# A change to a kernel

A Trainium2 kernel in Tile. Each change is traced through the code before it is run; then its result is given, and at the end why.

## The inputs

From the reference program:

~~~python
D_MODEL = 1024
BATCH = 1
SEQ = 256
DEPTH = 1
M_HEADS = 4
M_HEAD_DIM = D_MODEL // (2 * M_HEADS)
M_CHUNK = 64
CONV_W = 4
A_HEADS = 8
A_KV_GROUPS = 2
A_HPG = A_HEADS // A_KV_GROUPS
A_HEAD_DIM = D_MODEL // (2 * A_HEADS)
CMP_BLOCK = 32
CMP_STRIDE = 16
SEL_BLOCK = 64
SEL_TOP_N = 16
WINDOW = 512
Q_BLOCK = 128
FORCED_BONUS = 1e3
NUM_BUCKETS = 32
MAX_DISTANCE = 128
N_EXPERTS = 32
TOP_K = 4
D_EXPERT = D_MODEL
SWIGLU_LIMIT = 7.0
SWIGLU_ALPHA = 1.702
EXPERT_ROWS = 128
EPS = 1e-6
D_MIX = M_HEADS * M_HEAD_DIM + A_HEADS * A_HEAD_DIM
SPLIT_SIZES = (
    M_HEADS * M_HEAD_DIM,
    M_HEADS * M_HEAD_DIM,
    M_HEADS * M_HEAD_DIM,
    M_HEADS * M_HEAD_DIM,
    M_HEADS,
    M_HEADS,
    A_HEADS * A_HEAD_DIM,
    A_KV_GROUPS * A_HEAD_DIM,
    A_KV_GROUPS * A_HEAD_DIM,
    A_KV_GROUPS * A_HEAD_DIM,
    A_KV_GROUPS * A_HEAD_DIM,
    A_KV_GROUPS * A_HEAD_DIM,
    A_KV_GROUPS * A_HEAD_DIM,
    A_HEADS * 3,
)
D_IN = sum(SPLIT_SIZES)
DEPTH_2 = 2
def setup_inputs(seed=0):
    out = dict(first_inputs(seed))
    for name, value in second_inputs(seed + 1).items():
        if name != "x":
            out[name + "_2"] = value
    return out
def setup_inputs(seed=0):
    import zlib
    import numpy as np
    out = dict(_drawn_inputs(seed))
    spreads = {}
    factors = {'g_post_ffn': 3.16,
     'pos_cmp_k': 8.0,
     'b_router': 3.717,
     'b_up': 8.0,
     'b_down': 8.0,
     'q_norm_g_2': 8.0,
     'k_norm_g_2': 7.055,
     'lambda_q1_2': 3.279,
     'subln_g_2': 4.251,
     'b_rg_2': 8.0,
     'b_ig_2': 8.0,
     'rec_norm_g_2': 3.858,
     'norm_ffn_g_2': 3.72}
    for name, (base, spread) in spreads.items():
        noise = np.random.default_rng([zlib.crc32(name.encode()), seed]).standard_normal(out[name].shape)
        drawn = base * np.exp(spread * noise) if base else spread * noise
        out[name] = __import__('jax').numpy.asarray(drawn.astype(out[name].dtype))
    for name, factor in factors.items():
        out[name] = (out[name] * factor).astype(out[name].dtype)
    return out
~~~

## The kernel

This version passes the check below. Parts that the changes do not touch are left out, as marked.

~~~python
import math
from contextlib import ExitStack
import numpy as np
import concourse.bass as bass
import concourse.tile as tile
from concourse import mybir
F32 = mybir.dt.float32
F32R = mybir.dt.float32r
BF16 = mybir.dt.bfloat16
I32 = mybir.dt.int32
AF = mybir.ActivationFunctionType
ALU = mybir.AluOpType
AX = mybir.AxisListType
PSUM = bass.MemoryType.PSUM
DRAM = bass.MemoryType.DRAM
P = 128
T1 = 256
D = 1024
KT = 8
NE = 32
EPS = 1e-6
NEG = -1.0e30
NMETA = 16
T2 = T1 + NMETA
DFF = 2816
NW = 4
NWX = 1
# ... lines 28 to 38 stand in the diff
CO = {}
_o = 0
for _n, _w in COLS:
    CO[_n] = (_o, _w)
    _o += _w
NCOL = _o
CONST = [("cos", T2), ("sin", T2), ("rot", 128)]
KO = {}
_o = 0
for _n, _w in CONST:
    KO[_n] = (_o, _w)
    _o += _w
NCONST = _o
def _bucket(n):
    n = np.maximum(n, 0)
    nf = np.maximum(n, 1).astype(np.float32)
    large = 16 + (np.log(nf / np.float32(16)) / np.float32(math.log(128 / 16)) * np.float32(16)).astype(np.int32)
    large = np.minimum(large, 31)
    return np.where(n < 16, n, large)
def _shape_constants():
    k = np.zeros((P, NCONST), np.float32)
    def put(name, a):
        o, w = KO[name]
        k[: a.shape[0], o : o + w] = a
    inv = np.float32(500000.0) ** (-np.arange(0, 16, 2, dtype=np.float32) / np.float32(16))
    ang = np.arange(T2, dtype=np.float32)[:, None] * inv[None, :]
    cos = np.ones((P, T2), np.float32)
    sin = np.zeros((P, T2), np.float32)
    rot = np.zeros((P, P), np.float32)
# ... lines 68 to 75 left out
    put("cos", cos)
    put("sin", sin)
    put("rot", rot)
# ... lines 79 to 84 left out
def _tiles(w, n):
    kk, cc = w.shape[0] // P, w.shape[1] // P
    return _lay(w.reshape(kk, P, cc // n, n, P).transpose(2, 1, 3, 0, 4).reshape(cc // n, P, n * kk * P))
def _col(v):
    return v.reshape(-1, P).T
def host_layout(i):
    i = {k: np.asarray(v) for k, v in i.items()}
    o = {}
    x = i["x"][0]
    o["x"] = _lay(x.reshape(2, P, D).transpose(1, 0, 2))
    o["xT"] = _lay(x.T.reshape(KT, P, T1).transpose(1, 0, 2))
    o["kc"] = _shape_constants()
    cols = np.zeros((P, NCOL), np.float32)
# ... lines 98 to 104 stand in the diff
    put("g_pre_mix", _col(i["g_pre_mix"][0]))
    put("conv", i["conv_qk"][0].reshape(4, 8, P).transpose(2, 1, 0).reshape(P, 32))
    put("bi", i["b_gates"][0][:4, None])
    put("bf", i["b_gates"][0][4:, None])
    put("posk", i["pos_cmp_k"][0].reshape(16, P).T)
    put("posv", i["pos_cmp_v"][0].reshape(16, P).T)
    for l in range(2):
        put("norm_mix", _col(i["norm_mix_g_2"][l]), 8 * l)
        put("norm_ffn", _col(i["norm_ffn_g_2"][l]), 8 * l)
        put("qg", np.concatenate([i["q_norm_g_2"][l]] * 2)[:, None], l)
        put("kg", np.concatenate([i["k_norm_g_2"][l]] * 2)[:, None], l)
        put("subg", i["subln_g_2"][l][:, None], l)
        put("conv2", i["conv_w_2"][l].reshape(4, 4, P).transpose(2, 1, 0).reshape(P, 16), 16 * l)
        put("conv2b", _col(i["conv_b_2"][l]), 4 * l)
        put("brg", _col(i["b_rg_2"][l]), 4 * l)
        put("big", _col(i["b_ig_2"][l]), 4 * l)
        put("lru", _col(i["lru_L_2"][l]), 4 * l)
        put("recg", _col(i["rec_norm_g_2"][l]), 4 * l)
        for n, nm in enumerate(("lambda_q1_2", "lambda_k1_2", "lambda_q2_2", "lambda_k2_2")):
            put("lam", i[nm][l][:, None], 4 * l + n)
# ... lines 125 to 131 left out
    ig = np.concatenate([w[:, 2048:2052], np.zeros((D, 28), np.float32), w[:, 2052:2056]], 1)
# ... lines 133 to 136 left out
    oh = np.zeros((32, 384), np.float32)
    oh[_bucket(255 - np.arange(256)), np.arange(256)] = 1.0
    o["relb"] = np.concatenate([oh, i["rel_bias"]], 1)
    o["grow"] = _lay(np.concatenate([i["g_post_mix"], i["g_pre_ffn"], i["g_post_ffn"]], 0))
# ... lines 141 to 144 left out
    wup = i["w_up"][0].reshape(NE, 2, 4, P, 2, 1024).transpose(0, 4, 1, 3, 2, 5).reshape(NE, 4, P, 4096)
    wdn = i["w_down"][0].reshape(NE, 2, 4, P, 1024).transpose(0, 1, 3, 2, 4).reshape(NE, 2, P, 4096)
# ... lines 147 to 154 left out
    for l in range(2):
# ... lines 156 to 159 left out
        gu.append(_tiles(np.concatenate(parts, 1), 4))
# ... lines 161 to 165 left out
class Kernel:
# ... lines 167 to 170 left out
    def ps(self, name, w=512):
        return self.pp.tile([P, 512], F32, name=name, tag="ps")
    def rsqrt(self, pool, x, shape, name):
# ... lines 174 to 178 left out
        for _ in range(3):
# ... lines 180 to 198 left out
    def col(self, name, i=0, n=None):
        o, w = CO[name]
        return self.cols[:, o + i : o + i + (1 if n is None else n)]
    def build(self):
        tc, nc, d = self.tc, self.nc, self.d
        with ExitStack() as st:
# ... lines 205 to 212 left out
            with ExitStack() as s1:
                self.wx = s1.enter_context(tc.tile_pool(name="wx", bufs=NWX, side="right"))
                self.pb1 = s1.enter_context(tc.tile_pool(name="b1", bufs=1, side="right"))
# ... lines 216 to 220 left out
                with tc.tile_pool(name="post", bufs=1, reuse_waits="tile") as pm:
                    self.after_moe(pm)
            self.block2()
    def constants(self):
        nc, d, kp = self.nc, self.d, self.kp
        self.hT2 = kp.tile([P, KT, T2], F32, name="hT2")
        self.xT = self.hT2[:, :, 0:T1]
        nc.sync.dma_start(self.xT, d["xT"])
        self.cols = kp.tile([P, NCOL], F32, name="cols")
        nc.scalar.dma_start(self.cols, d["cols"])
        self.relb = self.pc.tile([32, 392], F32, name="relb")
        nc.gpsimd.dma_start(self.relb, d["relb"])
        self.bada = self.pb1.tile([12, 512], F32, name="bada")
        nc.scalar.dma_start(self.bada, d["bada"])
        self.ident = kp.tile([P, P], F32, name="ident")
        nc.gpsimd.memset(self.ident, 0.0)
        nc.gpsimd.affine_select(self.ident, self.ident, pattern=[[-1, P]], compare_op=ALU.not_equal,
# ... lines 238 to 244 stand in the diff
        done = i = 0
        for it in items:
            if callable(it):
                it()
                continue
            while done < min(len(prods), i + 1 + lead):
                src, _, eng = prods[done]
                src = src()
                n = src.shape[-1]
                hi = ph.tile([P, 128 * nk], F32R, name=f"wh{self.npc}", tag="whi")
                lo = ph.tile([P, 128 * nk], F32R, name=f"wl{self.npc}", tag="wlo")
                self.npc += 1
                self.split(hi[:, :n], lo[:, :n], src, eng)
                parts[done] = (hi, lo)
# ... lines 259 to 261 left out
    def lin_f(self, key, off, nk, xs, then, eng=None, m=P, step=8):
        nc = self.nc
        S = {}
        def prod(k0, k1):
            def f(hi, lo):
                if k0 == 0:
                    S["po"] = self.ps(f"ps_lin{self.nlin}")
                    self.nlin += 1
                po = S["po"]
                xh, xl = xs()
                nn = xh[0].shape[-1]
                for k in range(k0, k1):
                    a = slice((k - k0) * m, (k - k0) * m + m)
                    nc.tensor.matmul(po[:m, :nn], hi[:, a], xh[k], start=(k == 0), stop=False)
                    nc.tensor.matmul(po[:m, :nn], hi[:, a], xl[k], start=False, stop=False)
                    nc.tensor.matmul(po[:m, :nn], lo[:, a], xh[k], start=False, stop=(k == nk - 1))
# ... lines 278 to 282 left out
    def lin_t(self, key, off, n, xs, then, eng=None, order=tuple(range(KT))):
        nc = self.nc
        S = {}
        def prod(k0):
            first, last = k0 == order[0], k0 == order[-1]
            def f(hi, lo):
                if first:
                    S["po"] = [self.ps(f"ps_lin{self.nlin}_{tt}") for tt in range(2)]
                    self.nlin += 1
                xh, xl = xs()
                for tt in range(2):
                    po = S["po"][tt][:, :n]
                    t = slice(tt * P, tt * P + P)
                    nc.tensor.matmul(po, xh[k0][:, t], hi[:, :n], start=first, stop=False)
                    nc.tensor.matmul(po, xh[k0][:, t], lo[:, :n], start=False, stop=False)
                    nc.tensor.matmul(po, xl[k0][:, t], hi[:, :n], start=False, stop=last)
# ... lines 299 to 301 left out
        return [((lambda k0=k0: self.ld[key][:, off + k0 * n : off + k0 * n + n]), prod(k0), eng) for k0 in order]
    def mixer(self):
        tc, nc, d = self.tc, self.nc, self.d
        sa, sx = ExitStack(), ExitStack()
        pa = self.pa = sa.enter_context(tc.tile_pool(name="pa", bufs=1))
        self.pr = sa.enter_context(tc.tile_pool(name="prt", bufs=1))
        sm = ExitStack()
        self.pc = sm.enter_context(tc.tile_pool(name="pmod", bufs=1))
# ... lines 310 to 314 left out
        for nm, n in (("win", 0), ("win", 1), ("wcmp", None), ("wada", 4), ("win", 2), ("win", 3), ("wada", 5), ("wada", 6),
                      ("wint", 1), ("wada", 7), ("wint", 0), ("wada", 8), ("wada", 9), ("wada", 10), ("wada", 11),
                      ("wout", 0), ("wout", 1)):
            ld[nm, n] = self.load_w(d[nm] if n is None else d[nm][n], f"{nm}{n}")
        t8 = lambda nm, tag, dt: self.pb1.tile([P, KT, T1], dt, name=nm, tag=tag)
# ... lines 320 to 322 left out
        self.wr = self.pr.tile([P, KT, NE], F32, name="wr")
        nc.gpsimd.dma_start(self.wr.rearrange("p a b -> p (a b)"), d["wr"])
        self.br = self.pr.tile([P, NE], F32, name="br")
        nc.gpsimd.dma_start(self.br, d["br"].to_broadcast([P, NE]))
        self.modulate(self.pc)
        sm.close()
        ph = sa.enter_context(tc.tile_pool(name="wsplit1", bufs=LEAD1 + 1, reuse_waits="tile"))
# ... lines 330 to 334 left out
    def modulate(self, pc):
        tc, nc, d, pa = self.tc, self.nc, self.d, self.pa
        xT, bt = self.xT, self.bt
        sel = self.selm = pa.tile([P, 12], F32, name="selm")
        nc.gpsimd.memset(sel, 0.0)
        for j in range(4):
            nc.gpsimd.affine_select(sel, sel, pattern=[[-1, 12]], compare_op=ALU.not_equal, fill=1.0, base=-32 * j,
# ... lines 342 to 344 left out
        th = pc.tile([P, 8], F32, name="th")
        nc.scalar.activation(th, self.col("c", 0, 8), AF.Tanh, scale=0.5)
        nc.vector.tensor_scalar(th, th, 0.5, 0.5, op0=ALU.mult, op1=ALU.add)
        nc.vector.tensor_tensor(sc[:, 31:287:32], th, self.col("c", 0, 8), op=ALU.mult)
        pss = self.ps("ps_ss")
        for k in range(KT):
            sq = pc.tile([P, T1], F32, name=f"sq{k}", tag="sq", bufs=2)
            nc.scalar.activation(sq, xT[:, k], AF.Square)
            nc.tensor.matmul(pss[:, :T1], self.ones, sq, start=(k == 0), stop=(k == KT - 1))
        pt = self.ps("ps_tb")
        nc.tensor.matmul(pt[:8, :384], self.relb[:, 384:392], self.relb[:, 0:384], start=True, stop=True)
        strip = pc.tile([8, 384], F32, name="strip")
        nc.vector.tensor_copy(strip, pt[:8, :384])
# ... lines 358 to 365 left out
        nc.gpsimd.affine_select(flip, flip, pattern=[[1, P]], compare_op=ALU.not_equal,
                                fill=1.0, base=-(P - 1), channel_multiplier=1)
# ... lines 368 to 372 left out
        rb = self.rstd(pc, pss[:, :T1], [P, T1], D, "rx")
        nc.vector.tensor_tensor(xT, xT, rb.unsqueeze(1).to_broadcast([P, KT, T1]), op=ALU.mult)
        modc = pc.tile([P, 16], F32, name="modc")
        a1 = pc.tile([P, 8], F32, name="a1")
        for n in (0, 2, 1, 3):
            pm = self.ps(f"ps_mod{n}")
            self.mod_part(pm, n, 0, True, True)
            part = pc.tile([P, 512], F32, name=f"part{n}", tag="part", bufs=2)
            nc.scalar.copy(part, pm)
# ... lines 382 to 389 left out
            q = slice(4 * (n - 2), 4 * (n - 2) + 4)
            m = modc[:, 8 * (n - 2) : 8 * (n - 2) + 8]
            nc.vector.tensor_copy(m, pmc[:, 0:8])
            nc.vector.scalar_tensor_tensor(a1[:, q], m[:, 4:8], 1.0, self.col("g_pre_mix", 4 * (n - 2), 4),
# ... lines 394 to 399 left out
        def flips():
            for q in range(4):
# ... lines 402 to 404 left out
                nc.scalar.copy(bt[:, 2 * q : 2 * q + 2, :].rearrange("p a b -> p (a b)"), pf)
        self.flips = flips
        self.dbg("hT", xT)
    def mod_part(self, pm, n, row, first, last):
        nc = self.nc
        w = self.ld["wada", n]
        for k in range(KT):
            j = k % 4
            o = 31 + 32 * k - row
            nc.tensor.matmul(pm[32 * j : 32 * j + 32, :], self.sc[:, o : o + 32], w[:, k * 512 : k * 512 + 512],
                             start=(first and k < 4), stop=False)
        if last:
            b = self.ident[0:12, n : n + 32] if row == 0 else self.ident[0:12, 0:32]
            for j in range(4):
                c = slice(j * P, j * P + P)
                nc.tensor.matmul(pm[32 * j : 32 * j + 32, c], b, self.bada[:, c], start=False, stop=True)
    def mixer_items(self, sx):
# ... lines 422 to 424 left out
        t = lambda nm, shape, dt=F32: pa.tile(shape, dt, name=nm)
        tx = lambda nm, shape, tag=None, bufs=1: px.tile(shape, F32, name=nm, tag=tag or nm, bufs=bufs)
        xs = lambda: ([self.hhi[:, k] for k in range(KT)], [self.hlo[:, k] for k in range(KT)])
        mneg = tx("mneg", [P, 384])
        nc.gpsimd.memset(mneg, 0.0)
        for a, b in ((0, 128), (256, 384)):
            nc.gpsimd.affine_select(mneg[:, a:b], mneg[:, a:b], pattern=[[1, P]], compare_op=ALU.is_ge,
                                    fill=NEG, base=0, channel_multiplier=-1)
# ... lines 433 to 451 left out
            nc.vector.tensor_scalar(fv, fv, self.col("bf")[0:4], None, op0=ALU.add)
# ... lines 453 to 459 left out
            nc.vector.scalar_tensor_tensor(av, po[0:4], self.col("bi")[0:4], fc, op0=ALU.add, op1=ALU.subtract)
# ... lines 461 to 491 left out
        def compress(n):
            def f():
                w = ld["wcmp", None]
                pc = self.ps(f"ps_cmp{n}")
# ... lines 496 to 514 left out
        def values_c2():
# ... lines 516 to 519 left out
            nc.gpsimd.affine_select(vblk, vblk, pattern=[[-16, 8], [0, 64]], compare_op=ALU.is_ge, fill=0.0,
                                    base=0, channel_multiplier=1)
            nc.gpsimd.affine_select(vblk, vblk, pattern=[[16, 8], [0, 64]], compare_op=ALU.is_ge, fill=0.0,
                                    base=15, channel_multiplier=-1)
# ... lines 524 to 585 left out
        def turn(h):
            def f():
                e = B["e", h]
                pr = B["pr", h] = tx(f"pr{h}", [P, 2, 384], "pr", 2)
                for b in range(2):
                    pt = self.ps(f"ps_t{h}{b}")
# ... lines 592 to 686 left out
                    B["pm"] = self.ps("ps_modr")
                self.mod_part(B["pm"], n, n, n == 4, n == 11)
            return f
        def rows():
            pm = B["pms"] = self.pr.tile([P, 512], F32, name="pms", tag="pms")
# ... lines 692 to 701 left out
            nc.vector.scalar_tensor_tensor(a, m[:, 8:16], 1.0, self.col("g_pre_ffn", 0, 8), op0=ALU.add, op1=ALU.mult)
            self.wr2 = self.pr.tile([P, KT, NE], F32, name="wr2")
            nc.vector.tensor_tensor(self.wr2, self.wr, a.unsqueeze(2).to_broadcast([P, KT, NE]), op=ALU.mult)
        def rows2():
            pc = self.ps("ps_rc")
            for k in range(KT):
                nc.tensor.matmul(pc[:, 0:NE], B["modc2"][:, k : k + 1].to_broadcast([P, P]), self.wr[:, k],
                                 start=(k == 0), stop=(k == KT - 1))
            nc.vector.tensor_tensor(self.br, pc[:, 0:NE], self.br, op=ALU.add)
        def row2(n):
            def f():
                pm = self.ps(f"ps_row{n}")
                nc.tensor.matmul(pm, self.selm[:, n : n + 1].to_broadcast([P, P]), B["pms"], start=True, stop=True)
                hs = slice((n % 2) * 512, (n % 2) * 512 + 512)
                if n < 6:
                    nc.vector.tensor_tensor(self.g1[:, hs], pm, grow[n], op=ALU.mult)
                elif n < 8:
                    nc.scalar.copy(self.s2r[:, hs], pm)
                elif n < 10:
                    nc.vector.scalar_tensor_tensor(self.a2[:, hs], pm, 1.0, grow[n], op0=ALU.add, op1=ALU.mult)
                else:
                    nc.vector.tensor_tensor(self.g2[:, hs], pm, grow[n], op=ALU.mult)
            return f
        def turn_cat(k):
            def f():
                pt = self.ps(f"ps_ct{k}")
                for tt in range(2):
                    nc.tensor.transpose(pt[:, tt * P : tt * P + P], cat[:, tt, k * P : k * P + P], self.ident)
# ... lines 730 to 732 left out
                self.split(self.yhi[:, k], self.ylo[:, k], pt[:, :T1])
            return f
        self.py = []
        ys = lambda: ([self.yhi[:, k] for k in range(KT)], [self.ylo[:, k] for k in range(KT)])
        def end_att():
# ... lines 738 to 740 left out
            self.pb2 = self.sw2.enter_context(tc.tile_pool(name="b1b", bufs=1, side="right", reuse_waits="tile"))
            self.g2 = self.pb2.tile([P, D], F32, name="g2")
            self.bias_parts()
            self.w01 = [self.next_w(c, f"we_{i}") for i, c in enumerate(chunks)]
# ... lines 745 to 747 left out
        def F(key, n, then):
            a, b = self.lin_f(key, n * 1024, KT, xs, then, None, P, 4)
            return [a, b[:2] + (pool,)]
        def T(key, off, n, xs, then, order=tuple(range(KT))):
            return [p if i % 2 else p[:2] + (pool,) for i, p in enumerate(self.lin_t(key, off, n, xs, then, None, order))]
        def show():
            for nm, ap in (("vm", vm), ("so", so), ("kk", kk), ("qa", qa), ("vs", vs), ("mr", mr), ("acol", acol), ("qk", qk)):
                self.dbg(nm, ap)
        W0, W1, W2, W3 = (("win", n) for n in range(4))
        so_, vm_ = T(("wint", 1), 0, 512, xs, oin), T(("wint", 0), 0, 512, xs, vin)
        O = [T(("wout", n), 0, 512, ys, self.py.append, (4, 5, 6, 7, 0, 1, 2, 3)) for n in range(2)]
        it = self.lin_f("wins", 2240, KT, xs, gates, None, 36) + F(W0, 2, cin(0)) + F(W0, 3, cin(1))
        it += T("wins", 0, 280, xs, values) + [self.flips] + F(W0, 0, keys(0)) + F(W0, 1, keys(1)) + [gates2, compress(1), values_c]
# ... lines 761 to 768 left out
        it += [row1(11), mixed(2), turn_cat(6), turn_cat(7), rows, mixed(3), end_att, bias(0), rows2]
# ... lines 770 to 773 left out
    def close_mixer(self):
# ... lines 775 to 785 left out
        for tt in range(2):
            for n in range(2):
                hs = slice(n * 512, n * 512 + 512)
# ... lines 789 to 794 left out
        for tt in range(2):
            for k0 in range(0, KT, 4):
                pt = self.ps(f"ps_h{tt}{k0}")
                for k in range(4):
                    nc.tensor.transpose(pt[:, k * P : k * P + P], x[:, tt, (k0 + k) * P : (k0 + k) * P + P], self.ident)
                (nc.scalar.copy if k0 else nc.vector.tensor_copy)(
                    x1T[:, k0 : k0 + 4, tt * P : tt * P + P], pt.rearrange("p (a b) -> p a b", a=4))
            for k in range(KT):
                nc.tensor.matmul(pl[:, tt * NE : tt * NE + NE], x1T[:, k, tt * P : tt * P + P], self.wr2[:, k],
                                 start=(k == 0), stop=(k == KT - 1))
        r2 = self.rstd(pr, sv[:, 2:4], [P, 2], D, "rz")
        self.lg = pr.tile([P, 2, NE], F32, name="lgr")
        for tt in range(2):
            nc.vector.scalar_tensor_tensor(self.lg[:, tt], pl[:, tt * NE : tt * NE + NE], r2[:, tt : tt + 1], self.br,
# ... lines 809 to 811 left out
        for tt in range(2):
# ... lines 813 to 816 left out
    def router(self):
        tc, nc, d = self.tc, self.nc, self.d
        lg = self.lg
        W = [P, 2, NE]
        t = lambda nm, shape=W: self.pr.tile(shape, F32, name=nm)
        sel, eq, ce, t8, ng = t("sel"), t("eq"), t("ce"), t("t8", [P, 2, 8]), t("ng", [P, 2, 2])
        self.gate = gate = self.pb1.tile(W, F32, name="gate")
        self.slot = slot = self.pb1.tile(W, F32, name="slot")
        for tt in range(2):
            nc.vector.max(t8[:, tt], lg[:, tt])
        v4 = t8[:, :, 3:4].to_broadcast(W)
        nc.vector.tensor_tensor(sel, lg, v4, op=ALU.is_gt)
        nc.vector.tensor_tensor(gate, lg, t8[:, :, 0:1].to_broadcast(W), op=ALU.subtract)
        nc.scalar.activation(gate, gate, AF.Exp)
        nc.vector.tensor_tensor(eq, lg, v4, op=ALU.is_equal)
        nc.vector.tensor_reduce(ng[:, :, 0:1], sel, axis=AX.X, op=ALU.add)
        nc.vector.tensor_scalar(ng[:, :, 0:1], ng[:, :, 0:1], -1.0, 4.0, op0=ALU.mult, op1=ALU.add)
        for tt in range(2):
            nc.vector.tensor_tensor_scan(ce[:, tt], self.ones[:, 0:NE], eq[:, tt], 0.0, op0=ALU.mult, op1=ALU.add)
        nc.vector.tensor_tensor(ce, ce, ng[:, :, 0:1].to_broadcast(W), op=ALU.is_le)
        nc.vector.tensor_tensor(ce, ce, eq, op=ALU.mult)
        nc.vector.tensor_tensor(sel, sel, ce, op=ALU.add)
        below = t("below", [P, P])
        nc.gpsimd.memset(below, 1.0)
        nc.gpsimd.affine_select(below, below, pattern=[[1, P]], compare_op=ALU.is_gt, fill=0.0,
                                base=0, channel_multiplier=-1)
        pr = self.ps("ps_rank")
        nc.tensor.matmul(pr[:, 0:NE], below, sel[:, 0], start=True, stop=True)
        nc.tensor.matmul(pr[:, NE : 2 * NE], self.ones, sel[:, 0], start=True, stop=False)
        nc.tensor.matmul(pr[:, NE : 2 * NE], below, sel[:, 1], start=False, stop=True)
        nc.vector.tensor_tensor(gate, gate, sel, op=ALU.mult)
        nc.vector.tensor_reduce(ng[:, :, 1:2], gate, axis=AX.X, op=ALU.add)
        nc.vector.reciprocal(ng[:, :, 1:2], ng[:, :, 1:2])
        nc.vector.tensor_tensor(gate, gate, ng[:, :, 1:2].to_broadcast(W), op=ALU.mult)
        nc.vector.scalar_tensor_tensor(slot, pr[:, 0 : 2 * NE].rearrange("p (a b) -> p a b", a=2), 1.0, sel,
                                       op0=ALU.add, op1=ALU.mult)
        nc.vector.tensor_scalar(slot, slot, -1.0, None, op0=ALU.add)
        self.sel = self.pb1.tile(W, F32, name="selk")
        nc.gpsimd.tensor_copy(self.sel, sel)
        self.dbg("gate", gate)
        self.dbg("slot", slot)
    def sort_experts(self, px):
        nc, pb, sel = self.nc, self.pb1, self.sel
        pc = self.ps("ps_cnt")
        for tt in range(2):
            nc.tensor.matmul(pc[0:32, 0:1], sel[:, tt], self.ones[:, 0:1], start=(tt == 0), stop=(tt == 1))
        for tt in range(2):
            nc.tensor.matmul(pc[0:32, 2:34], self.ones[:, 0:32], sel[:, tt], start=(tt == 0), stop=(tt == 1))
        t = lambda nm, w=32: px.tile([32, w], F32, name=nm)
        cnt, key, row, gr, eq, rank, ev = t("s_cnt", 1), t("s_key", 1), t("s_row"), t("s_gr"), t("s_eq"), t("s_rank", 1), t("s_ev", 1)
# ... lines 867 to 872 left out
        nc.gpsimd.affine_select(lt, lt, pattern=[[-1, 32]], compare_op=ALU.is_gt, fill=0.0, base=0, channel_multiplier=1)
        nc.vector.tensor_tensor(gr, first[:, 0:32], self.ident[0:32, 0:32], op=ALU.mult)
        nc.vector.tensor_reduce(first[:, 32:33], gr, axis=AX.X, op=ALU.add)
        nc.vector.tensor_tensor(gr, self.iotas[0:32, 0:32], self.ident[0:32, 0:32], op=ALU.mult)
        nc.vector.tensor_reduce(ev, gr, axis=AX.X, op=ALU.add)
        nc.vector.tensor_copy(cnt, pc[0:32, 0:1])
        nc.vector.tensor_tensor(key, cnt, first[:, 32:33], op=ALU.add)
        nc.vector.tensor_tensor(row, pc[0:32, 2:34], first[:, 0:32], op=ALU.add)
        nc.vector.tensor_scalar(gr, row, key, None, op0=ALU.is_gt)
        nc.vector.scalar_tensor_tensor(eq, row, key, lt, op0=ALU.is_equal, op1=ALU.mult)
        nc.vector.tensor_tensor(gr, gr, eq, op=ALU.add)
        nc.vector.tensor_reduce(rank, gr, axis=AX.X, op=ALU.add)
        perm = t("s_perm")
        nc.vector.tensor_scalar(perm, self.iotas[0:32, 0:32], rank, None, op0=ALU.is_equal)
        po = self.ps("ps_ord")
        nc.tensor.matmul(po[0:1, 0:32], ev, perm, start=True, stop=True)
        nc.tensor.matmul(po[0:1, 32:64], cnt, perm, start=True, stop=True)
        self.eord = pb.tile([1, NE], I32, name="eord")
        nc.vector.tensor_copy(self.eord, po[0:1, 0:32])
# ... lines 892 to 897 stand in the diff
        self.rem = pb.tile([1, NE + 1], I32, name="rem")
        nc.vector.tensor_copy(self.rem, rem)
        ptr = self.ps("ps_sgT")
        src = (self.slot, self.gate)
        for i in range(2):
            for tt in range(2):
                nc.tensor.transpose(ptr[0:32, i * T1 + tt * P : i * T1 + tt * P + P], src[i][:, tt], self.ident)
        sg = px.tile([P, 2 * T1], F32, name="s_sg", tag="y", bufs=2)[0:32]
        nc.scalar.copy(sg, ptr[0:32, :])
        pso = self.ps("ps_sgo")
        for i in range(2):
            for tt in range(2):
                nc.tensor.matmul(pso[:, (2 * i + tt) * 32 : (2 * i + tt) * 32 + 32],
                                 sg[:, i * T1 + tt * P : i * T1 + tt * P + P], perm, start=True, stop=True)
        self.sslot = pb.tile([P, 2, NE], F32, name="sslot")
        self.sgate = pb.tile([P, 2, NE], F32, name="sgate")
        nc.vector.tensor_copy(self.sslot.rearrange("p a b -> p (a b)"), pso[:, 0:64])
        nc.vector.tensor_copy(self.sgate.rearrange("p a b -> p (a b)"), pso[:, 64:128])
        r3 = px.tile([32, 3, 32], F32, name="s_r3")
        nc.vector.tensor_copy(r3, self.ident[0:32, 0:32].unsqueeze(1).to_broadcast([32, 3, 32]))
        p3 = self.ps("ps_p3")
        nc.tensor.matmul(p3[0:96, 0:32], r3.rearrange("p a b -> p (a b)"), perm, start=True, stop=True)
        self.perm3 = pb.tile([96, NE], BF16, name="perm3")
        nc.vector.tensor_copy(self.perm3, p3[0:96, 0:32])
    def next_w(self, src, name, second=False):
# ... lines 923 to 927 left out
        elif second or i >= NW2 + NW + NWX:
# ... lines 929 to 933 left out
    def bias_parts(self):
        nc, d = self.nc, self.d
        self.bpart = self.pb2.tile([96, 3072], BF16, name="bpart")
# ... lines 937 to 939 left out
        for q in range(3):
            nc.gpsimd.affine_select(e3, e3, pattern=[[-1, 2]], compare_op=ALU.not_equal, fill=1.0, base=-32 * q,
                                    channel_multiplier=1)
        nc.gpsimd.tensor_copy(self.e3, e3)
    def bias_part(self, c):
        def f():
            nc = self.nc
            b = self.pr.tile([96, 512], F32, name=f"bx{c}", tag="bx", bufs=2)
            o = self.bpart[:, c * 512 : c * 512 + 512]
            nc.scalar.dma_start(b, self.d["bexp"][:, c * 512 : c * 512 + 512])
            nc.scalar.copy(o, b)
            nc.vector.tensor_tensor(b, b, o, op=ALU.subtract)
            for q in (32, 64):
                r = slice(q, q + 32)
                nc.scalar.copy(o[r], b[r])
            r = slice(64, 96)
            nc.vector.tensor_tensor(b[r], b[r], o[r], op=ALU.subtract)
            nc.scalar.copy(o[r], b[r])
        return f
    def expert_chunks(self, r):
        d = self.d
        out = []
        for c in range(6):
            src = d["wexp"][r, c] if isinstance(r, int) else d["wexp"][bass.ds(r, 1), c].rearrange("a p f -> (a p) f")
            out.append(src)
# ... lines 965 to 978 stand in the diff
            self.acc = self.hT2.rearrange("p a b -> p (a b)")[:, 0 : 2 * D].rearrange("p (a b) -> p a b", a=2)
            nc.gpsimd.memset(self.acc, 0.0)
            col01 = [(self.slot[:, :, r : r + 1], self.gate[:, :, r : r + 1], self.e3[:, r : r + 1]) for r in range(2)]
            for r in order:
                if r == 0:
                    w = self.w01
                elif r == 1:
                    src = self.expert_chunks(1)
                    w = [self.next_w(src[c], f"we1_{c}") for c in range(6)]
                else:
# ... lines 989 to 1011 stand in the diff
            self.wx = None
            self.load2(0)
            with tc.If(nc.values_load(self.rem[0:1, NE : NE + 1], min_val=-T1, max_val=T1) > 0):
                self.overflow()
    def overflow(self):
        tc, nc, pm = self.tc, self.nc, self.pm
# ... lines 1018 to 1026 stand in the diff
                        src = self.expert_chunks(e)
                        w = [self.next_w(src[c], f"wo{lo}_{b}_{c}", True) for c in range(6)]
                        nc.vector.tensor_copy(cslot, self.sslot[:, :, bass.ds(r, 1)])
                        nc.vector.tensor_copy(cgate, self.sgate[:, :, bass.ds(r, 1)])
                        nc.vector.tensor_copy(cperm, self.perm3[:, bass.ds(r, 1)])
                        xg = self.gather([(cslot,)], float(cap + 64 * b), 64, f"o{lo}_{b}")
                        self.expert((cslot, cgate, cperm), float(cap + 64 * b), 64, w, xg, f"o{lo}_{b}")
    def gather(self, cols, base, m, tag):
        nc, pm = self.nc, self.pm
        n = m * len(cols)
        oh = pm.tile([P, 2, n], F32, name=f"oh{tag}", tag="oh", bufs=2)
        for i, c in enumerate(cols):
            for tt in range(2):
# ... lines 1040 to 1046 stand in the diff
                for tt in range(2):
                    nc.tensor.matmul(pg[:, (k - k0) * n : (k - k0) * n + n], self.h2[:, tt, k * P : k * P + P], oh[:, tt],
                                     start=(tt == 0), stop=(tt == 1))
            q = min(KT, k0 + per) - k0
            nc.scalar.copy(xg[:, k0 : k0 + q].rearrange("p a b -> p (a b)"), pg[:, : q * n])
        return xg
# ... lines 1053 to 1084 stand in the diff
            nc.vector.tensor_scalar(gl[i], pu[i], 7.0, 0.5, op0=ALU.min, op1=ALU.mult)
# ... lines 1086 to 1115 stand in the diff
        self.xhi = p2.tile([P, KT, T2], F32R, name="xhi")
        self.xlo = p2.tile([P, KT, T2], F32R, name="xlo")
        x, acc, hT = self.x, self.acc, self.hT2
        nc.scalar.copy(self.xhi[:, :, 0:NMETA], self.metan)
        nc.vector.tensor_tensor(self.xlo[:, :, 0:NMETA], self.metan, self.xhi[:, :, 0:NMETA].bitcast(F32), op=ALU.subtract)
        xn = []
        for tt in range(2):
            ss = pm.tile([P, 2], F32, name=f"ssm{tt}", tag="ssm", bufs=2)
            jk = pm.tile([P, D], F32, name=f"jkm{tt}", tag="xg", bufs=2)
            nc.scalar.activation(jk, acc[:, tt], AF.Square, accum_out=ss[:, 0:1])
            r = self.rstd(pm, ss[:, 0:1], [P, 1], D, f"rm{tt}")
            nc.vector.scalar_tensor_tensor(jk, acc[:, tt], r, self.g2, op0=ALU.mult, op1=ALU.mult)
            nc.vector.tensor_tensor(x[:, tt], x[:, tt], jk, op=ALU.add)
            nc.scalar.activation(jk, x[:, tt], AF.Square, accum_out=ss[:, 1:2])
            r = self.rstd(pm, ss[:, 1:2], [P, 1], D, f"rn{tt}")
            nc.vector.tensor_scalar(jk, x[:, tt], r, None, op0=ALU.mult)
            xn.append(jk)
        self.dbg("x2", x)
        g = self.col("norm_mix", 0, 8)
        for k in range(KT):
            pt = self.ps(f"ps_xn{k}")
            for tt in range(2):
                nc.tensor.transpose(pt[:, tt * P : tt * P + P], xn[tt][:, k * P : k * P + P], self.ident)
            hi, lo = self.xhi[:, k, NMETA:], self.xlo[:, k, NMETA:]
            nc.scalar.activation(hi, pt[:, :T1], AF.Copy, scale=g[:, k : k + 1])
            nc.vector.scalar_tensor_tensor(lo, pt[:, :T1], g[:, k : k + 1], hi.bitcast(F32), op0=ALU.mult, op1=ALU.subtract)
        for k in range(0, KT, 2):
            pt = self.ps(f"ps_x2{k}")
            for i in range(2):
                for tt in range(2):
                    nc.tensor.transpose(pt[:, i * T1 + tt * P : i * T1 + tt * P + P],
                                        x[:, tt, (k + i) * P : (k + i) * P + P], self.ident)
            nc.scalar.copy(hT[:, k : k + 2, NMETA:], pt.rearrange("p (a b) -> p a b", a=2))
# ... lines 1149 to 1159 left out
    def split(self, hi, lo, src, eng=None):
        nc = self.nc
        nc.scalar.copy(hi, src)
        (eng or nc.vector).tensor_tensor(lo, src, hi.bitcast(F32), op=ALU.subtract)
    def col_rstd(self, pool, acc, n, num, name):
        nc = self.nc
        q = n // 4
        pc = self.ps(name + "c")
        for j in range(4):
            nc.tensor.matmul(pc[0:q, j : j + 1], acc[:, j * q : j * q + q], self.ones[:, 0:1], start=True, stop=True)
        r = self.rstd(pool, pc[0:q, 0:4], [q, 4], num, name)
        pr = self.ps(name + "r")
        for j in range(4):
            nc.tensor.matmul(pr[:, j * q : j * q + q], r[:, j : j + 1].to_broadcast([q, P]), self.ident[0:q, 0:q],
                             start=True, stop=True)
        return pr[:, :n]
    def sum_sq(self, pool, k, t0, name):
        nc = self.nc
        n = T2 - t0
        src = self.hT2[:, k, t0:]
        if k == 0:
            self.ssum = pool.tile([P, T2], F32, name=f"{name}sum", tag="ssum", bufs=1)
# ... lines 1182 to 1186 left out
    def norm_h(self, pool, g, t0, name):
        nc = self.nc
        n = T2 - t0
        r = self.col_rstd(pool, self.ssum[:, :n], n, D, name)
        for k in range(KT):
            t = pool.tile([P, T2], F32, name=f"{name}x{k}", tag="nsq", bufs=2)
            nc.vector.scalar_tensor_tensor(t[:, :n], self.hT2[:, k, t0:], g[:, k : k + 1], r, op0=ALU.mult, op1=ALU.mult)
            self.split(self.xhi[:, k, :n], self.xlo[:, k, :n], t[:, :n], nc.gpsimd if k % 3 == 1 else nc.vector)
    def xparts(self, t0, n):
        return lambda: ([self.xhi[:, k, t0 : t0 + n] for k in range(KT)], [self.xlo[:, k, t0 : t0 + n] for k in range(KT)])
    def block2(self):
        tc, nc, d = self.tc, self.nc, self.d
        with ExitStack() as s:
            self.ph = s.enter_context(tc.tile_pool(name="wsplit", bufs=LEAD + 1, reuse_waits="tile"))
# ... lines 1201 to 1205 left out
            for tt in range(2):
                for c in range(2):
                    ot = self.ph.tile([P, 1024], F32R, name=f"ot{tt}{c}", tag="whi").bitcast(F32)[:, 0:512]
                    pt = self.ps(f"ps_out{tt}{c}")
                    for k in range(4):
                        nc.tensor.transpose(pt[:, k * P : k * P + P],
                                            hT[:, 4 * c + k, NMETA + tt * P : NMETA + tt * P + P], self.ident)
                    nc.scalar.copy(ot, pt)
                    nc.sync.dma_start(self.out[tt * P : tt * P + P, c * 512 : c * 512 + 512], ot)
    def consts2(self, p2):
# ... lines 1216 to 1225 left out
        for o, w, off in ((0, T2, 144), (T2, 144, 16)):
            nc.gpsimd.affine_select(m2[:, o : o + w], m2[:, o : o + w], pattern=[[-1, w]], compare_op=ALU.is_ge,
                                    fill=NEG, base=off, channel_multiplier=1)
        self.ma = ma = p2.tile([16, 16], F32, name="ma")
        nc.gpsimd.memset(ma, 0.0)
        nc.gpsimd.affine_select(ma, ma, pattern=[[-1, 16]], compare_op=ALU.is_ge, fill=NEG, base=0, channel_multiplier=1)
# ... lines 1232 to 1237 left out
        lc = self.col("lam", 0, 8).rearrange("p (a b) -> p a b", b=2)
# ... lines 1239 to 1245 left out
        for l in range(2):
# ... lines 1247 to 1249 left out
            nc.vector.tensor_scalar(self.subg[:, l : l + 1], self.col("subg", l), 1.0 - li, None, op0=ALU.mult)
        self.qgs = p2.tile([P, 2], F32, name="qgs")
        nc.vector.tensor_scalar(self.qgs, self.col("qg", 0, 2), 0.125, None, op0=ALU.mult)
        self.hbias = []
        for nm in ("brg", "big"):
            t = p2.tile([P, 8], F32, name="h" + nm)
            nc.vector.tensor_scalar(t, self.col(nm, 0, 8), 0.5, None, op0=ALU.mult)
            self.hbias.append(t)
        L = self.col("lru", 0, 8)
        t8 = lambda nm: p2.tile([P, 8], F32, name=nm)
        ab, e, s, s2, acc = t8("la"), t8("le8"), t8("ls"), t8("ls2"), t8("lacc")
# ... lines 1261 to 1266 left out
        nc.vector.memset(acc, 1.0 / 15.0)
        for c in (13, 11, 9, 7, 5, 3, 1):
            nc.vector.tensor_tensor(acc, acc, s2, op=ALU.mult)
            nc.vector.tensor_scalar(acc, acc, 1.0 / c, None, op0=ALU.add)
        nc.vector.tensor_tensor(acc, acc, s, op=ALU.mult)
        nc.vector.tensor_scalar(ab, L, -1.0, 0.0, op0=ALU.mult, op1=ALU.max)
        self.hla = p2.tile([P, 8], F32, name="hla")
        nc.vector.scalar_tensor_tensor(self.hla, acc, 2.0, ab, op0=ALU.mult, op1=ALU.add)
# ... lines 1275 to 1279 left out
        pm = self.ps("ps_meta")
        for k in range(KT):
            nc.tensor.matmul(pm[:, 0:NMETA], self.ones, self.metan[:, k], start=(k == 0), stop=(k == KT - 1))
        r = self.rstd(p2, pm[:, 0:NMETA], [P, NMETA], D, "rmeta")
        for k in range(KT):
            nc.vector.scalar_tensor_tensor(self.metan[:, k], self.metaT[:, k], self.col("norm_mix", k), r,
                                           op0=ALU.mult, op1=ALU.mult)
    def layer2(self, l):
        tc, nc, d = self.tc, self.nc, self.d
        hT = self.hT2
        t0 = NMETA * l
        nq = T2 - t0
        st = ExitStack()
        B = {}
        def tile_(nm, shape, dt=F32, tag=None, bufs=1):
            return B["px"].tile(shape, dt, name=f"{nm}_{l}", tag=tag or nm, bufs=bufs)
        def part(nm, k):
            key = (nm, k // 4)
            if key not in B:
                tag = {("yhi", 0): "rr", ("yhi", 1): "ii", ("ylo", 0): "xc", ("ylo", 1): "gl"}[key]
                B[key] = tile_(f"{nm}{k // 4}", [P, 4, T2], F32R, tag)
            return B[key][:, k % 4]
        def begin():
            B["px"] = st.enter_context(tc.tile_pool(name=f"mix{l}", bufs=1, reuse_waits="tile"))
            for nm in ("ry", "rt"):
# ... lines 1305 to 1311 left out
        def conv(n):
# ... lines 1313 to 1423 left out
        def vtr(n):
            def f():
                v, vt = B["v", n], B["vt"]
                pt = self.ps(f"ps_v{l}{n}")
# ... lines 1428 to 1481 left out
        def turn(h):
            def f():
                a, ea = B["e", h][:, 0], B["ea", h]
                pt = self.ps(f"ps_pt{l}{h}")
# ... lines 1486 to 1493 left out
                at = B["at", h] = tile_(f"at{h}", [P, 384], tag="at2", bufs=2)
# ... lines 1495 to 1498 left out
        def value(h):
            def f():
                at, ax, vt = B["at", h], B["ax", h], B["vt"]
# ... lines 1502 to 1589 left out
~~~

## The check

Each version is built for the chip and then run in the instruction-level simulator with its race detector on. The run must end, and the outputs must be finite and agree with the reference within bounds. A version can fail by a data race, a semaphore race, a deadlock, NaN or inf, wrong values, a read of memory that it has not written, or a refusal by the build. The simulator fills memory that was never written with NaN and refuses most reads of bytes that still belong to an earlier tile. Tile gives a tile its slot at its first write; tiles of one tag take their slots in the order in which the code first writes them, while other ready work may be reordered; a deadlock over slots is found when the kernel is built.

## Change 1, to the kernel above

~~~diff
--- before.py
+++ after.py
@@ -28,11 +28,12 @@
 NW2 = 1
 NW3 = 1
 NHEAVY = 4
+NSMALL = 12
 LEAD = 4
 LEAD1 = 3
 NFF = DFF // P
 COLS = [
-    ("iota", 128), ("iotas", 128), ("c", 8), ("g_pre_mix", 8), ("g_pre_ffn", 8), ("conv", 32), ("bi", 1), ("bf", 1), ("posk", 16), ("posv", 16),
+    ("iotas", 128), ("c", 8), ("g_pre_mix", 8), ("g_pre_ffn", 8), ("conv", 32), ("bi", 1), ("bf", 1), ("posk", 16), ("posv", 16),
     ("norm_mix", 16), ("qg", 2), ("kg", 2), ("subg", 2), ("conv2", 32), ("conv2b", 8),
     ("brg", 8), ("big", 8), ("lru", 8), ("recg", 8), ("norm_ffn", 16), ("lam", 8),
 ]
@@ -98,7 +99,6 @@
     def put(name, a, sub=0):
         s, w = CO[name]
         cols[: a.shape[0], s + sub : s + sub + a.shape[1]] = a
-    put("iota", np.tile(np.arange(64, dtype=np.float32), 2)[None].repeat(P, 0))
     put("iotas", np.arange(P, dtype=np.float32)[None].repeat(P, 0))
     put("c", _col(i["c"][0]))
     put("g_pre_ffn", _col(i["g_pre_ffn"][0]))
@@ -238,7 +238,7 @@
                                 fill=1.0, base=0, channel_multiplier=1)
         self.ones = kp.tile([P, P], F32, name="ones")
         nc.vector.memset(self.ones, 1.0)
-        self.iota, self.iotas = self.col("iota", 0, P), self.col("iotas", 0, P)
+        self.iotas = self.col("iotas", 0, P)
     def run(self, items, ph, lead, nk):
         prods = [it for it in items if not callable(it)]
         parts = {}
@@ -892,6 +892,7 @@
         cap = px.tile([1, NE], F32, name="s_cap")
         nc.gpsimd.memset(cap, 64.0)
         nc.gpsimd.memset(cap[:, 2 : 2 + NHEAVY], 128.0)
+        nc.gpsimd.memset(cap[:, NE - NSMALL :], 32.0)
         rem = px.tile([1, NE + 1], F32, name="s_rem")
         nc.vector.tensor_tensor(rem[:, 0:NE], po[0:1, 32:64], cap, op=ALU.subtract)
         nc.vector.tensor_reduce(rem[:, NE:], rem[:, 0:NE], axis=AX.X, op=ALU.max)
@@ -965,14 +966,18 @@
         return out
     def moe(self):
         tc, nc = self.tc, self.nc
-        heavy = list(range(2, 2 + NHEAVY))
-        light = list(range(2 + NHEAVY, NE))
-        order = [0, 1]
-        n = NHEAVY + 1
-        for i in range(n):
-            order += light[len(light) * i // n : len(light) * (i + 1) // n]
-            order += heavy[i : i + 1]
-        lights = [r for r in order if r not in heavy]
+        slots = [64, 64] + [128] * NHEAVY + [64] * (NE - 2 - NHEAVY - NSMALL) + [32] * NSMALL
+        groups = [[[r] for r in range(2, 2 + NHEAVY)]]
+        for lo, hi in ((2 + NHEAVY, NE - NSMALL), (NE - NSMALL, NE)):
+            groups.append([list(range(i, min(i + 4, hi))) for i in range(lo, hi, 4)])
+        order = [[0], [1]]
+        while any(groups):
+            for g in (1, 0, 2, 0):
+                order += groups[g][:1]
+                del groups[g][:1]
+        after = {g[0]: g for g in order}
+        order = sum(order, [])
+        ahead = {}
         with ExitStack() as s:
             self.wp3 = s.enter_context(tc.tile_pool(name="w3", bufs=NW3, side="right", reuse_waits="tile"))
             pm = self.pm = s.enter_context(tc.tile_pool(name="moe", bufs=1, side="right", reuse_waits="tile"))
@@ -989,23 +994,21 @@
                     reg = nc.sync.value_load(self.eord[0:1, r : r + 1], min_val=0, max_val=NE - 1)
                     src = self.expert_chunks(reg)
                     w = [self.next_w(src[c], f"we{r}_{c}") for c in range(6)]
-                n = 128 if r in heavy else 64
+                n = slots[r]
                 if r < 2:
                     col = col01[r]
                     if r == 0:
                         x01 = self.gather(col01, 0.0, 64, "01")
                         self.sort_experts(pm)
                     xg = x01[:, :, r * 64 : r * 64 + 64]
-                elif n == 128:
-                    col = (self.sslot[:, :, r : r + 1], self.sgate[:, :, r : r + 1], self.perm3[:, r : r + 1])
-                    xg = self.gather([col], 0.0, 128, f"{r}")
                 else:
                     col = (self.sslot[:, :, r : r + 1], self.sgate[:, :, r : r + 1], self.perm3[:, r : r + 1])
-                    i = lights.index(r) - 2
-                    if i % 4 == 0:
-                        g4 = lights[i + 2 : i + 6]
-                        xg4 = self.gather([(self.sslot[:, :, q : q + 1],) for q in g4], 0.0, 64, f"{r}")
-                    xg = xg4[:, :, (i % 4) * 64 : (i % 4) * 64 + 64]
+                    if r not in ahead:
+                        g = after[r]
+                        xs = self.gather([(self.sslot[:, :, q : q + 1],) for q in g], 0.0, n, f"{r}")
+                        for i, q in enumerate(g):
+                            ahead[q] = xs[:, :, i * n : i * n + n]
+                    xg = ahead[r]
                 self.expert(col, 0.0, n, w, xg, f"{r}")
                 if r == 0:
                     self.consts2(self.kp)
@@ -1018,9 +1021,9 @@
         cslot = pm.tile([P, 2, 1], F32, name="o_slot")
         cgate = pm.tile([P, 2, 1], F32, name="o_gate")
         cperm = pm.tile([96, 1], BF16, name="o_perm")
-        for lo, hi, cap in ((0, 2, 64), (2, 2 + NHEAVY, 128), (2 + NHEAVY, NE, 64)):
+        for lo, hi, cap in ((0, 2, 64), (2, 2 + NHEAVY, 128), (2 + NHEAVY, NE - NSMALL, 64), (NE - NSMALL, NE, 32)):
             with tc.For_i(lo, hi, 1) as r:
-                for b in range((T1 - cap) // 64):
+                for b in range(-(-(T1 - cap) // 64)):
                     rem = nc.values_load(self.rem[0:1, bass.ds(r, 1)], min_val=-T1, max_val=T1)
                     with tc.If(rem > 64 * b):
                         e = nc.sync.value_load(self.eord[0:1, bass.ds(r, 1)], min_val=0, max_val=NE - 1)
@@ -1040,7 +1043,7 @@
                 nc.vector.tensor_scalar(oh[:, tt, i * m : i * m + m], self.iotas[:, 0:m], base, c[0][:, tt],
                                         op0=ALU.add, op1=ALU.is_equal)
         xg = pm.tile([P, KT, n], F32, name=f"xg{tag}", tag="xg", bufs=2)
-        per = 512 // n
+        per = 512 // n if 512 % n == 0 else 2
         for k0 in range(0, KT, per):
             pg = self.ps(f"ps_g{tag}_{k0}")
             for k in range(k0, min(KT, k0 + per)):
@@ -1053,32 +1056,34 @@
     def expert(self, col, base, m, w, xg, tag):
         nc, pm = self.nc, self.pm
         slot, gate, perm = col
-        two = m == 64
-        nb = 1 if two else 2
-        t = lambda nm, bufs=2: [pm.tile([P, 512], F32, name=f"{nm}{tag}_{i}", tag=nm, bufs=bufs) for i in range(nb)]
+        q = P // m
+        nb = 2 if q == 1 else 1
+        wd = min(512, 1024 // q)
+        t = lambda nm, bufs=2: [pm.tile([P, 512], F32, name=f"{nm}{tag}_{i}", tag=nm, bufs=bufs)[:, :wd] for i in range(nb)]
         sel = perm.to_broadcast([96, m])
         pg = pm.tile([P, 2, P], F32, name=f"pg{tag}", tag="pg", bufs=2)
-        io = self.iota if two else self.iotas
+        io = self.iotas[:, 0:m].unsqueeze(1).to_broadcast([P, q, m])
         for tt in range(2):
-            nc.vector.tensor_scalar(pg[:, tt], io, base, slot[:, tt], op0=ALU.add, op1=ALU.is_equal)
+            o = pg[:, tt].rearrange("p (a b) -> p a b", b=m)
+            nc.vector.tensor_scalar(o, io, base, slot[:, tt], op0=ALU.add, op1=ALU.is_equal)
             nc.vector.tensor_scalar(pg[:, tt], pg[:, tt], gate[:, tt], None, op0=ALU.mult)
         ppg = self.ps(f"ps_pg{tag}")
         for tt in range(2):
             nc.tensor.transpose(ppg[:, tt * P : tt * P + P], pg[:, tt], self.ident)
         gt = pm.tile([P, T1], F32, name=f"gt{tag}", tag="gt", bufs=2)
         nc.scalar.copy(gt, ppg[:, :T1])
-        half = (slice(0, 64), slice(64, 128))
+        rows = [slice(i * m, i * m + m) for i in range(q)]
         def product(lhs, ws, boff, name):
             po = [self.ps(f"{name}{i}") for i in range(nb)]
-            dst = [po[0][half[0], :], po[0][half[1], :]] if two else [po[0], po[1]]
+            dst = [po[0][r, :wd] for r in rows] if q > 1 else po
             for k in range(KT):
-                for s in range(2):
-                    o = (k % 4) * 1024 + s * 512
-                    nc.tensor.matmul(dst[s], lhs(k), ws[k // 4][:, o : o + 512], start=(k == 0), stop=False)
-            for s in range(2):
-                o = boff + s * 512
-                nc.tensor.matmul(dst[s], sel, self.bpart[:, o : o + 512], start=False, stop=True)
-            return po
+                for s in range(len(dst)):
+                    o = (k % 4) * 1024 + s * wd
+                    nc.tensor.matmul(dst[s], lhs(k), ws[k // 4][:, o : o + wd], start=(k == 0), stop=False)
+            for s in range(len(dst)):
+                o = boff + s * wd
+                nc.tensor.matmul(dst[s], sel, self.bpart[:, o : o + wd], start=False, stop=True)
+            return [p[:, :wd] for p in po]
         pu = product(lambda k: xg[:, k], w[0:2], 0, f"ps_u{tag}")
         gl, sg, li, at = t("gl"), t("sg", 3), t("li"), t("at")
         for i in range(nb):
@@ -1086,30 +1091,32 @@
             nc.scalar.activation(sg[i], gl[i], AF.Tanh, scale=1.702)
             nc.vector.scalar_tensor_tensor(sg[i], sg[i], 1.0, gl[i], op0=ALU.add, op1=ALU.mult)
         pl = product(lambda k: xg[:, k], w[2:4], 1024, f"ps_l{tag}")
+        nt = wd // P
         for i in range(nb):
             nc.vector.tensor_scalar(li[i], pl[i], 7.0, -7.0, op0=ALU.min, op1=ALU.max)
             nc.vector.scalar_tensor_tensor(li[i], li[i], 1.0, sg[i], op0=ALU.add, op1=ALU.mult)
             pt = self.ps(f"ps_at{tag}{i}")
-            for c in range(4):
+            for c in range(nt):
                 nc.tensor.transpose(pt[:, c * P : c * P + P], li[i][:, c * P : c * P + P], self.ident)
-            nc.scalar.copy(at[i], pt)
-        if two:
-            lhs = lambda k: at[0][:, (k % 4) * P + 64 * (k // 4) : (k % 4) * P + 64 * (k // 4) + 64]
+            nc.scalar.copy(at[i], pt[:, :wd])
+        if q == 1:
+            lhs = lambda k: at[k // 4][:, (k % 4) * P : (k % 4) * P + P]
         else:
-            lhs = lambda k: at[k // 4][:, (k % 4) * P : (k % 4) * P + P]
+            lhs = lambda k: at[0][:, (k % nt) * P + m * (k // nt) : (k % nt) * P + m * (k // nt) + m]
         py = product(lhs, w[4:6], 2048, f"ps_d{tag}")
         y = t("y")
         for i in range(nb):
             nc.scalar.copy(y[i], py[i])
-        for tt in range(2):
-            for s in range(2):
-                pc = self.ps(f"ps_c{tag}{tt}{s}")
-                if two:
-                    nc.tensor.matmul(pc, gt[half[s], tt * P : tt * P + P], y[0][half[s], :], start=True, stop=True)
-                else:
-                    nc.tensor.matmul(pc, gt[:, tt * P : tt * P + P], y[s], start=True, stop=True)
-                a = self.acc[:, tt, s * 512 : s * 512 + 512]
-                nc.vector.tensor_tensor(a, a, pc, op=ALU.add)
+        per = 512 // wd
+        for s in range(1024 // wd):
+            yr = y[0][rows[s], :] if q > 1 else y[s]
+            gr = gt[rows[s]] if q > 1 else gt
+            for t0 in range(0, 2, per):
+                pc = self.ps(f"ps_c{tag}{t0}{s}")
+                for tt in range(t0, t0 + per):
+                    nc.tensor.matmul(pc[:, (tt - t0) * wd : (tt - t0) * wd + wd], gr[:, tt * P : tt * P + P], yr, start=True, stop=True)
+                a = self.acc[:, t0 : t0 + per, s * wd : s * wd + wd]
+                nc.vector.tensor_tensor(a, a, pc.rearrange("p (a b) -> p a b", a=per), op=ALU.add)
     def after_moe(self, pm):
         nc, p2 = self.nc, self.p2
         self.dbg("y2", self.acc)
~~~

### Trace

1. The hunks, in order.
 - Constants: `NSMALL = 12` is added and the `iota` column group (128 wide) leaves `COLS`.
 - `host_layout`: the matching `put("iota", ...)` goes.
 - `constants`: `self.iota` goes and `self.iotas` stays.
 - `sort_experts`: one more memset on `cap`, tile `[1, 32]`.
 - `moe`: new `slots`, `groups`, `order`, `after` and `ahead`; gathers now go by group on tags `oh` and `xg`.
 - `overflow`: four ranges, and a rounded-up block count.
 - `gather`: `per` gains a fallback.
 - `expert`: `q`, `nb`, `wd`, `io`, `rows`, `dst`, `nt`, `lhs` and the combine into `acc` change (tags `pg`, `gt`, `gl`, `sg`, `li`, `at`, `y`, `ps`).

2. Is a removed name still read? `CO` and `NCOL` are both computed from `COLS`, so every later column shifts on host and chip alike. The printed readers use `self.iotas`: `gather`, `perm`, `ev` and `expert`. The only printed reader of `self.iota` was in `expert`, and it is replaced. `two`, `half`, `heavy` and `lights` have no printed reader left. The declaration of the `cols` input is not printed.

3. Do `cap` and `slots` agree? `cap` becomes 64 at 0..1, 128 at 2..5, 64 at 6..19, and 32 at `NE - NSMALL` = 20 to 31. `slots` is 2 + 4 + 14 + 12 = 32 entries with the same values. The memsets overlap and stand on one engine, and Tile's access history orders them and the later Vector subtraction.

4. Does `order` visit every rank once? `groups[0]` is [2],[3],[4],[5]; `groups[1]` is [6..9],[10..13],[14..17],[18,19]; `groups[2]` is [20..23],[24..27],[28..31]. Trip 1 gives 6..9, 2, 20..23, 3. Trip 2 gives 10..13, 4, 24..27, 5. Trip 3 gives 14..17 and 28..31. Trip 4 gives 18,19. An empty slice adds nothing, and `any(groups)` then ends the loop. With 0 and 1 that is 32 ranks, each once, and still six `next_w` calls per rank, so the weight sequence keeps its count.

5. Can a group's `xg` be overwritten while still needed, or deadlock? Rank 6 is not in `ahead`, so `after[6]` is fetched and one `xg6` of n = 256 is gathered; 7, 8 and 9 slice it. The next gather comes at rank 2, after all four experts. The `xg` tiles alternate over two slots: x01, xg6, xg2, xg20, xg3. Rank 2's gather needs x01 free, and ranks 0 and 1 are already issued. No tile waits on a reader written after the tile that replaces it.

6. Gather shapes. The n values are 128 (x01), 256, 128 for [18,19], 128 for heavy, 128 for four small ones, and 64 in overflow. All divide 512, so `per` is 4, 2 or 8, and the fallback 2 is not taken. A PSUM tile is filled with `per * n` = 512 columns and copied whole. Each `(k-k0)*n` group starts and stops before the next begins, so clearing bits there harms nothing, since data is kept.

7. `expert` with m = 32: `q` = 4, `nb` = 1, `wd` = min(512, 256) = 256. `dst` is partitions 0, 32, 64 and 96 of one bank, columns 0:256. Four groups are open at once, each with its own `start`. Does one clear another? The Trainium skill's PSUM page gives the zero region on trn2 as bank × the quadrants written; each group writes exactly one quadrant. For m = 64 the two groups take quadrants {0,1} and {2,3}; for m = 128 each has its own bank. All 32 partitions of a quadrant are written, so reading `po[0][:, :256]` meets no unwritten byte.

8. Do different row tiles share a bank in `product`? K is 128 for weights and 96 for the bias, both starting at row 0; only the column tile moves. Output start 96 also occurs in `mod_part`, and the skill's TensorE page allows 0/32/64/96.

9. Weight and bias columns. For s = 3, k = 7: `o` = 3*1024 + 768, width 256, ending at 4096, the chunk width. The bias ends at 2048 + 768 + 256 = 3072, the width of `bpart`. Both are in range, and features s*256.. match the row blocks.

10. The activation transposes. `li[0]` is [128, 256], rows s*32 + slot. `nt` = 2 blocks are transposed into 256 columns, and `at` copies 256. Feature block k is features 128k.., that is s = k//2, c = k%2. `lhs` reads (k%2)*128 + 32*(k//2), width 32; k = 7 gives 224:256. Correct. With m = 64, `nt` = 4 reproduces the old expression; with m = 128 `at[k // 4]` is unchanged.

11. The one-hot. `io` is `[P, q, m]`, a stride-0 repeat of iotas 0..m-1; `o` is `pg[:, tt]` as `[P, q, m]`. The scalar is `[P,1]`. For m = 64 it equals the old tiled iota; for m = 32 it is 0..31 four times. A free-dimension repeat is legal on a Vector input. The multiply then covers all 128 columns.

12. The combine, the newest access. For m = 32: `per` = 2, s runs 0..3, t0 = 0. `pc` gets columns 0:256 for tt = 0 and 256:512 for tt = 1, lhsT `gt[32s:32s+32]`, rhs `y[0][32s:32s+32, 0:256]`. Do both operands share a start partition? Yes, 32s, including 96, which the TensorE page lists as a row tile. Could two row tiles hit one bank, which the PSUM page calls a collision? Both matmuls of one `pc` use the same s, and the next s takes another `ps` tile, whose slot is released only after the Vector add. The second `start=True` clears bits of a finished group only, and its data stays.

13. The add: `acc[:, 0:2, s*256:...]` is `[P,2,256]`, and `pc` rearranged with a = 2 is the same. For wd = 512, per = 1: `[P,1,512]` on both sides, with s in 0..1 and t0 in 0, 1. There is one PSUM input. Every (token half, column block) is added once.

14. Overflow. cap 32: `-(-(224)//64)` is 4, with bases 32, 96, 160 and 224 covering slots to 287, past 255. cap 64 gives 3 and cap 128 gives 2. `rem > 64*b` with rem = cnt − 32 opens block b exactly when slot 32 + 64b exists. The tag starts with `lo` 0, 2, 6 or 20, so names are distinct. `m` is 64 there, so `q` = 2. Slots 0..31 went through the main pass, so nothing is counted twice.

15. Space: no tile grows; the constants shrink by 512 bytes per partition and `xg` peaks at the same n = 256.

16. Weighing: no step leaves a fault. The riskiest new access is the K = 32 combine at start partition 96 with two halves in one bank; it is closed by `pc = self.ps(...)` being taken inside the s loop, so one bank sees one row tile, and by the allowed start 96. The remaining doubt is a builder limit on that row position or an unprinted reader of `self.iota`. The forecast is a pass.

Verdict before the run: it passes the check (chance of passing: 84 in 100).

### Result

The version passed the check.

## Why change 1 passed

A near version deadlocked:

~~~text
DeadlockException: Deadlock detected!
Tile we8_1_3617 (needed by I-3618, InstDMACopy from kernel.py::933) is waiting for a slot of tag 'w' of pool 'w' (bufs=4); all of that tag's slots are held by we2_0_3454, we2_1_3456, we2_3_3460, we2_4_3462.
Tile xg2_3469 (needed by I-3479, InstTensorCopy from kernel.py::1052) is waiting for a slot of tag 'xg' of pool 'moe' (bufs=2); all of that tag's slots are held by xg20_3095, xg6_2823.
Tile pg10_3895 (needed by I-3896, InstTensorScalarPtr from kernel.py::1066) is waiting for a slot of tag 'pg' of pool 'moe' (bufs=2); all of that tag's slots are held by pg8_3627, pg9_3744.
[cut]
~~~

From that version to this one:

~~~diff
--- before.py
+++ after.py
@@ -968,12 +968,14 @@
         tc, nc = self.tc, self.nc
         slots = [64, 64] + [128] * NHEAVY + [64] * (NE - 2 - NHEAVY - NSMALL) + [32] * NSMALL
-        heavy = list(range(2, 2 + NHEAVY))
-        light = [list(range(2 + NHEAVY, NE - NSMALL)), list(range(NE - NSMALL, NE))]
-        order = [0, 1]
-        n = NHEAVY + 1
-        for i in range(n):
-            for g in light:
-                order += g[len(g) * i // n : len(g) * (i + 1) // n]
-            order += heavy[i : i + 1]
+        groups = [[[r] for r in range(2, 2 + NHEAVY)]]
+        for lo, hi in ((2 + NHEAVY, NE - NSMALL), (NE - NSMALL, NE)):
+            groups.append([list(range(i, min(i + 4, hi))) for i in range(lo, hi, 4)])
+        order = [[0], [1]]
+        while any(groups):
+            for g in (1, 0, 2, 0):
+                order += groups[g][:1]
+                del groups[g][:1]
+        after = {g[0]: g for g in order}
+        order = sum(order, [])
         ahead = {}
         with ExitStack() as s:
@@ -1003,5 +1005,5 @@
                     col = (self.sslot[:, :, r : r + 1], self.sgate[:, :, r : r + 1], self.perm3[:, r : r + 1])
                     if r not in ahead:
-                        g = [q for q in order[order.index(r) :] if slots[q] == n and q >= 2][: {128: 1, 64: 4, 32: 6}[n]]
+                        g = after[r]
                         xs = self.gather([(self.sslot[:, :, q : q + 1],) for q in g], 0.0, n, f"{r}")
                         for i, q in enumerate(g):
~~~

The easiest place to break was the life of the grouped `xg` tiles: tag `xg` has `bufs=2`, and one gather serves several ranks. In the near version `order` ran 6, 7, 20, 21, 2, 8, and so on, while `g` looked ahead through `order` for up to four or six ranks of equal size. `xg6` therefore served 6 to 9 and `xg20` served 20 to 25. At rank 2 both slots were held: 8 and 9 still had to read `xg6`, and 22 to 25 still had to read `xg20`. The message says so: `xg2_3469` waits, held by `xg20_3095` and `xg6_2823`. Rank 2's weights already fill tag `w`, so `we8_1` waits on them, which closes the cycle with the readers of `xg6`.

The rule comes from the code and the message: a slot frees only after its tile's last reader, and tiles of a tag are first written in code order. Here `order += groups[g][:1]` puts each group in whole and `g = after[r]` gathers exactly that group. When a new `xg` is written, every reader of the tile two gathers back stands earlier in `order`.

The four-way product also holds: each group writes one quadrant, and the Trainium skill's PSUM page makes that the zero region. In the combine, each `pc` is fed from one row range.

The trace in hindsight. The forecast was right. Step 5, resting on the order worked out in step 4, decided it: xg6 is finished before rank 2's gather, and the two slots take x01, xg6, xg2, xg20, xg3 in turn. Recounts agree: 32 ranks once each, 4096 and 3072 as column ends, 224:256 for the last `lhs`, and overflow bases 32, 96, 160, 224. The result settles, for build and simulator, the doubt about the row position at 96 and the one about an unprinted reader of `self.iota`; it settles nothing about the chip, where this version is not run. Step 2 noted that the declaration of `cols` is left out.

To carry over. When one gathered tile serves several loop trips, list the order of trips and check that, at each new write of its tag, no more than `bufs` − 1 earlier tiles still have readers to come.
